# A change to a kernel

A Trainium2 kernel in Tile for eight cores. Each change is traced through the code before it is run; then its result is given, and at the end why.

## The inputs

From the reference program:

~~~python
D_MODEL = 1024
BATCH = 1
SEQ = 256
DEPTH = 1
HEAD_DIM = 64
HEADS_DIFF = 4
HEADS_MOBA = 8
N_HEADS_TOTAL = HEADS_DIFF + HEADS_MOBA
DIFF_WIDTH = HEADS_DIFF * 2 * HEAD_DIM
MOBA_WIDTH = HEADS_MOBA * HEAD_DIM
MIX_WIDTH = DIFF_WIDTH + MOBA_WIDTH
IN_PROJ_WIDTH = 3 * MIX_WIDTH
DIFF_Q_BLOCK = 128
MOBA_BLOCK = 256
MOBA_TOPK = 3
MOBA_Q_CHUNK = 16
NUM_BUCKETS = 32
MAX_DISTANCE = 2048
N_GROUPS = 4
EXPERTS_PER_GROUP = 8
N_EXPERTS = N_GROUPS * EXPERTS_PER_GROUP
EXPERTS_PER_TOKEN = 2
EXPERT_HIDDEN = 256
DISPATCH_CHUNK = 256
RMS_EPS = 1e-6
NEG_INF = -1e30
kernel_name = 'hybrid_diffattn_moba_hier_moe'
_drawn_inputs = setup_float32
def setup_float32(seed: int = 0) -> dict:
    key = jax.random.key(0)
    ks = jax.random.split(key, 20)
    f32 = jnp.float32
    def nrm(k, shape, scale):
        return jax.random.normal(k, shape, f32) * scale
    def gain(k, shape):
        return 1.0 + 0.05 * jax.random.normal(k, shape, f32)
    return {
        'x': nrm(ks[0], (BATCH, SEQ, D_MODEL), 1.0),
        'norm1_g': gain(ks[1], (DEPTH, D_MODEL)),
        'w_in': nrm(ks[2], (DEPTH, D_MODEL, IN_PROJ_WIDTH), D_MODEL ** -0.5),
        'diff_q_g': gain(ks[3], (DEPTH, HEAD_DIM)),
        'diff_k_g': gain(ks[4], (DEPTH, HEAD_DIM)),
        'lambda_q1': nrm(ks[5], (DEPTH, HEAD_DIM), 0.1),
        'lambda_k1': nrm(ks[6], (DEPTH, HEAD_DIM), 0.1),
        'lambda_q2': nrm(ks[7], (DEPTH, HEAD_DIM), 0.1),
        'lambda_k2': nrm(ks[8], (DEPTH, HEAD_DIM), 0.1),
        'diff_sub_g': gain(ks[9], (DEPTH, 2 * HEAD_DIM)),
        'moba_q_g': gain(ks[10], (DEPTH, HEAD_DIM)),
        'moba_k_g': gain(ks[11], (DEPTH, HEAD_DIM)),
        'rel_bias': nrm(ks[12], (NUM_BUCKETS, N_HEADS_TOTAL), 0.5),
        'w_out': nrm(ks[13], (DEPTH, MIX_WIDTH, D_MODEL), MIX_WIDTH ** -0.5),
        'norm2_g': gain(ks[14], (DEPTH, D_MODEL)),
        'router_group': nrm(ks[15], (DEPTH, D_MODEL, N_GROUPS), D_MODEL ** -0.5),
        'router_expert': nrm(ks[16], (DEPTH, N_GROUPS, D_MODEL, EXPERTS_PER_GROUP), D_MODEL ** -0.5),
        'w_gate': nrm(ks[17], (DEPTH, N_EXPERTS, D_MODEL, EXPERT_HIDDEN), D_MODEL ** -0.5),
        'w_up': nrm(ks[18], (DEPTH, N_EXPERTS, D_MODEL, EXPERT_HIDDEN), D_MODEL ** -0.5),
        'w_down': nrm(ks[19], (DEPTH, N_EXPERTS, EXPERT_HIDDEN, D_MODEL), EXPERT_HIDDEN ** -0.5),
    }
def setup_float32(seed=0):
    import zlib
    import numpy as np
    out = dict(_drawn_inputs(seed))
    spreads = {}
    factors = {'lambda_q1': 8.0, 'moba_q_g': 3.675, 'moba_k_g': 3.434}
    for name, (base, spread) in spreads.items():
        noise = np.random.default_rng([zlib.crc32(name.encode()), seed]).standard_normal(out[name].shape)
        drawn = base * np.exp(spread * noise) if base else spread * noise
        out[name] = __import__('jax').numpy.asarray(drawn.astype(out[name].dtype))
    for name, factor in factors.items():
        out[name] = (out[name] * factor).astype(out[name].dtype)
    return out
def setup_inputs():
    return {k: jnp.asarray(v).astype(jnp.bfloat16) for k, v in setup_float32(0).items()}
~~~

## The kernel

This version passes the check below.

~~~python
import contextlib
import math
import numpy as np
from concourse import bass, mybir
from concourse.masks import make_identity
F32 = mybir.dt.float32
F16 = mybir.dt.float16
BF16 = mybir.dt.bfloat16
ACT = mybir.ActivationFunctionType
ALU = mybir.AluOpType
AX = mybir.AxisListType
N_CORES = 8
TOK = 256
D = 1024
KT = 8
SLOTS = 32
CAP = 32
EPL = 4
EPS = 1e-6
NEG = -1e30
LAMBDA_INIT = 0.8 - 0.6 * math.exp(0.0)
ALL = ("core_a", "core_b", "hbm")
def input_shard_spec():
    return {
        "w_in": (None, None, "core_a"),
        "w_gate": (None, ALL, None, None),
        "w_up": (None, ALL, None, None),
        "w_down": (None, ALL, None, None),
    }
def _t5_bucket(n):
    n = np.maximum(n, 0)
    nf = np.maximum(n, 1).astype(np.float32)
    large = 16 + (np.log(nf / np.float32(16)) / np.float32(math.log(2048 / 16)) * np.float32(16)).astype(np.int32)
    return np.where(n < 16, n, np.minimum(large, 31))
def _bucket_onehot():
    b = np.zeros((33, 384), np.float16)
    dist = 255 - np.arange(384)
    bk = _t5_bucket(dist)
    for j in range(32):
        b[j] = (bk == j) & (dist >= 0)
    b[32] = dist < 0
    return b
P_ISD, P_NISD, P_EXPO, P_ISD8, P_NISD8, P_END = 0, 1, 2, 3, 4, 5
def _core_table():
    t = np.zeros((N_CORES, 128, P_END), np.float32)
    for c in range(N_CORES):
        isd = 1.0 if c < 4 else 0.0
        t[c, :, P_ISD] = isd
        t[c, :, P_NISD] = 1.0 - isd
        t[c, :, P_EXPO] = -0.5 * isd
        t[c, :, P_ISD8] = 0.125 * isd
        t[c, :, P_NISD8] = 0.125 * (1.0 - isd)
    return t.reshape(N_CORES * 128, P_END)
def kernel(tc, ins, outs):
    nc = tc.nc
    out = outs[0]
    group = [list(range(N_CORES))]
    x, w_in, w_out = ins["x"], ins["w_in"], ins["w_out"]
    oh33_d = nc.inline_tensor(_bucket_onehot(), name="const_oh")
    core_d = nc.inline_tensor(_core_table(), name="core_table")
    with (
        tc.sbuf_pool(name="sb", bufs=1) as sb,
        tc.psum_pool(name="pj", bufs=1) as pj,
        tc.psum_pool(name="ps", bufs=7) as ps,
        tc.manual_schedule(),
        contextlib.ExitStack() as stack,
    ):
        T2 = range(2)
        def one(name, shape=(128, 512), dt=F32):
            return ps.tile(list(shape), dt, name=name, tag="b")
        def mm(o, l, r, first, last=True):
            nc.tensor.matmul(o, l, r, start=first, stop=last, skip_group_check=True)
        idt = sb.tile([128, 128], F16, name="idt")
        blkt = sb.tile([128, 128], F16, name="blkt")
        trit = sb.tile([128, 128], F16, name="trit")
        jmt = sb.tile([128, 128], F16, name="jmt")
        iot = sb.tile([128, SLOTS], F16, name="iot")
        oh33 = sb.tile([33, 384], F16, name="oh33")
        ctab = sb.tile([128, P_END], F32, name="ctab")
        xt = sb.tile([128, 2, D], BF16, name="xt")
        win = sb.tile([128, 3, KT, 128], BF16, name="win")
        rb = sb.tile([33, 12], BF16, name="rb")
        g1 = sb.tile([128, 8], BF16, name="g1")
        g2 = sb.tile([128, 8], BF16, name="g2")
        gq4 = sb.tile([128, 4], BF16, name="gq4")
        subg = sb.tile([128, 1], BF16, name="subg")
        lamt = sb.tile([1, 4, 64], BF16, name="lamt")
        g2r = sb.tile([8, 128], BF16, name="g2r")
        g2f = sb.tile([128, 8], F32, name="g2f")
        rtE = sb.tile([128, 4, 64], BF16, name="rtE")
        rtG = sb.tile([128, 8, 4], BF16, name="rtG")
        wout = sb.tile([128, KT, 128], BF16, name="wout")
        wor = sb.tile([128, D], BF16, name="wor")
        dz = sb.tile([128, 512], BF16, name="dz")
        nc.vector.memset(dz[:], 0.0)
        extra = sb.tile([128, 2, D], BF16, name="extra")
        nc.vector.memset(extra[:], 0.0)
        identb = sb.tile([128, 128], BF16, name="identb")[:]
        lam_names = ["lambda_q1", "lambda_q2", "lambda_k1", "lambda_k2"]
        gq_names = ["diff_q_g", "diff_k_g", "moba_q_g", "moba_k_g"]
        wv = w_in[0].rearrange("(p k) (s c) -> s p k c", p=128, s=3)
        nc.sync.dma_start(out=xt[:, 0], in_=x[0, 0:128, :])
        pid_a = nc.scalar.partition_id()
        nc.sync.dma_start(out=g1[:], in_=ins["norm1_g"][0].rearrange("(p k) -> p k", k=8))
        nc.sync.dma_start(out=xt[:, 1], in_=x[0, 128:256, :])
        nc.gpsimd.memset(rb[:], NEG)
        nc.sync.dma_start(out=oh33[:], in_=oh33_d[:, :])
        nc.gpsimd.dma_start(out=rb[0:32, :], in_=ins["rel_bias"][:, :])
        make_identity(nc, identb)
        off_a = (pid_a % 4) * 128
        nc.scalar.dma_start(out=win[:, 0], in_=wv[0][:, :, bass.ds(off_a, 128)])
        nc.scalar.preload_act_table_set("natural_log_exp_and_others")
        pid_s = nc.sync.partition_id()
        off_s = (pid_s % 4) * 128
        my_cols = bass.ds(pid_s * 128, 128)
        nc.sync.dma_start(out=win[:, 1], in_=wv[1][:, :, bass.ds(off_s, 128)])
        nc.sync.dma_start(out=ctab[:], in_=core_d[my_cols, :])
        nc.sync.dma_start(out=win[:, 2], in_=wv[2][:, :, bass.ds(off_s, 128)])
        pid_v = nc.vector.partition_id()
        for i in range(4):
            nc.gpsimd.dma_start(out=gq4[:, i:i + 1], in_=bass.AP(tensor=ins[gq_names[i]], offset=0, ap=[[0, 2], [1, 64], [1, 1]]))
        for i in range(4):
            nc.gpsimd.dma_start(out=lamt[:, i], in_=ins[lam_names[i]][0:1, :])
        nc.gpsimd.dma_start(out=subg[:], in_=ins["diff_sub_g"][0].rearrange("(p o) -> p o", o=1))
        nc.gpsimd.dma_start(out=g2[:], in_=ins["norm2_g"][0].rearrange("(p k) -> p k", k=8))
        nc.gpsimd.memset(jmt[:], 0.0)
        nc.gpsimd.affine_select(out=jmt[:], in_=jmt[:], compare_op=ALU.not_equal, fill=1.0, base=-127, pattern=[[1, 128]], channel_multiplier=1)
        pid_g = nc.gpsimd.partition_id()
        ya_y = [sb.tile([128, 8, 128], F16, name=f"yall{t}") for t in T2]
        wpa = sb.tile([128, 8, 36], F16, name="wpa")
        ssa = [sb.tile([128, 8, 1], F32, name=f"ssa{t}") for t in T2]
        x1a = [sb.tile([128, 8, 128], F16, name=f"x1a{t}") for t in T2]
        ya0 = sb.tile([128, 8, 2, 64], BF16, name="ya0")
        fa0 = sb.tile([128, 2, 8, 64], BF16, name="fa0")
        ya = [sb.tile([128, 8, 64], BF16, name=f"ya1{t}") for t in T2]
        fa = [sb.tile([128, 8, 64], BF16, name=f"fa1{t}") for t in T2]
        bufs = [b[:] for b in [wout, wpa, ya0, fa0] + ssa + ya_y + x1a + ya + fa]
        cc = stack.enter_context(tc.collective(replica_groups=group, shared_outs=bufs, sems=14))
        sems = list(cc.sems)
        def gather_to(dst, src):
            s = sems.pop()
            cc.remote_dma_broadcast_einops(dst, src, remote_sem=s, repeat="R p f -> S p R f")
            return s, dst
        def scatter_to(dst, src):
            s = sems.pop()
            cc.remote_dma_broadcast_einops(dst, src, remote_sem=s, rearrange="R p S c -> S p R c")
            return s, dst
        def arrive(h):
            cc.wait_inc(h[0], 16, acquire=[h[1]])
        junkp = pj.tile([128, 512], F32, name="junkp", tag="j")
        lamp = junkp[:, 448:450]
        def warm(n, cols=448):
            for _ in range(n):
                nc.tensor.matmul(junkp[:, 0:cols], dz[:, 0:128], dz[:, 0:cols], start=True, stop=True)
        ones = sb.tile([128, 128], F16, name="ones")
        nc.vector.memset(ones[:], 1.0)
        qz = sb.tile([128, 2, TOK], F16, name="qz")
        nc.vector.memset(qz[:], 0.0)
        ve = sb.tile([128, 2, 2, 129], F16, name="ve")
        nc.vector.memset(ve[:, :, :, 128:129], 1.0)
        onef = sb.tile([1, 128], F32, name="onef")
        nc.vector.memset(onef[:], 1.0)
        eps = sb.tile([128, 1], F32, name="eps")
        nc.vector.memset(eps[:], EPS)
        eps128 = sb.tile([128, 1], F32, name="eps128")
        nc.vector.memset(eps128[:], 128 * EPS)
        nc.vector.memset(blkt[:], 0.0)
        for i in T2:
            nc.vector.memset(blkt[64 * i:64 * i + 64, 64 * i:64 * i + 64], 1.0 / 64)
        nc.vector.tensor_copy(idt[:], identb)
        ident, blk = idt[:], blkt[:]
        tri, jmat, iota = trit[:], jmt[:], iot[:]
        warm(5)
        xv = xt[:].rearrange("p t (c k) -> p t k c", k=8)
        hT = sb.tile([128, KT, TOK], F16, name="hT")
        xT = sb.tile([128, 2, KT, 128], BF16, name="xT")
        ss1 = sb.tile([128, 2], F32, name="ss1")
        junk = sb.tile([128, D], F32, name="junk")
        g1f = sb.tile([128, 8], F32, name="g1f")
        rb16 = sb.tile([33, 16], BF16, name="rb16")
        rb2 = sb.tile([33, 2], BF16, name="rb2")
        urow = sb.tile([2, 384], BF16, name="urow")
        bias = sb.tile([128, 2, 256], BF16, name="bias")
        tpd = [one(f"tpd{t}", (128, 5, 128), BF16) for t in T2]
        tpa = [one(f"tpa{t}", (128, 3, 128), BF16) for t in T2]
        def x_transposes(t):
            for k in range(5):
                nc.tensor.transpose(tpd[t][:, k], xv[:, t, k], identb)
            for k in range(3):
                nc.tensor.transpose(tpa[t][:, k], xv[:, t, 5 + k], identb)
        def x_gain(t):
            ts = slice(t * 128, (t + 1) * 128)
            nc.vector.tensor_tensor(hT[:, 0:5, ts], tpd[t][:], g1f[:, 0:5].unsqueeze(2).to_broadcast([128, 5, 128]), ALU.mult)
            for k in range(3):
                nc.scalar.activation(hT[:, 5 + k, ts], tpa[t][:, k], ACT.Copy, scale=g1f[:, 5 + k:6 + k])
        nc.scalar.activation(junk[:], xt[:, 0], ACT.Square, accum_out=ss1[:, 0:1])
        nc.vector.tensor_copy(g1f[:], g1[:])
        x_transposes(0)
        x_gain(0)
        nc.vector.tensor_copy(rb16[:, 0:8].rearrange("p (h j) -> p h j", j=2), rb[:, 0:4].unsqueeze(2).to_broadcast([33, 4, 2]))
        nc.vector.tensor_copy(rb16[:, 8:16], rb[:, 4:12])
        nc.vector.tensor_copy(rb2[:], rb16[:, bass.ds(pid_v * 2, 2)])
        x_transposes(1)
        x_gain(1)
        up = one("up", (2, 384))
        nc.tensor.matmul(up[:], rb2[:], oh33[:], start=True, stop=True)
        nc.scalar.activation(urow[:], up[:], ACT.Copy)
        junkd = sb.tile([128, D], F32, name="junkd")
        nc.vector.scalar_tensor_tensor(junkd[:], xt[:, 1], 1.0, xt[:, 1], ALU.mult, ALU.mult, accum_out=ss1[:, 1:2])
        for j in T2:
            row = urow[j:j + 1, :]
            windows = bass.AP(tensor=row.tensor, offset=row.offset, ap=[list(row.ap[0]), [1, 128], [1, 256]])
            nc.sync.dma_start(out=bias[:, j], in_=windows)
        nc.sync.dma_start(out=wor[:], in_=w_out[0, my_cols, :])
        nc.sync.dma_start(out=rtE[:].rearrange("p g (k e) -> p g k e", k=8), in_=ins["router_expert"][0].rearrange("g (p k) e -> p g k e", k=8))
        nc.sync.dma_start(out=rtG[:], in_=ins["router_group"][0].rearrange("(p k) g -> p k g", k=8))
        nc.sync.dma_start(out=g2r[:].rearrange("k (j c) -> k j c", j=2), in_=ins["norm2_g"][0].rearrange("(j k c) -> k j c", j=2, k=8))
        wgu, wd = [], []
        for e in range(EPL):
            wgu.append(sb.tile([128, KT, 2, 256], BF16, name=f"wgu{e}"))
            wd.append(sb.tile([128, 2, D], BF16, name=f"wd{e}"))
        pieces = []
        for e in range(EPL):
            for wi, nm in enumerate(("w_gate", "w_up")):
                for j in range(2):
                    src = ins[nm][0, e, j * 512:(j + 1) * 512, :].rearrange("(k c) f -> c k f", k=8)
                    pieces.append((wgu[e][64 * j:64 * j + 64, :, wi], src))
        for n in range(2):
            for e in range(EPL):
                src = ins["w_down"][0, e].rearrange("(m p) c -> p m c", p=128)
                w = 256 if (n, e) == (1, EPL - 1) else 512
                for c in range(n * 512, n * 512 + 512, w):
                    pieces.append((wd[e][:, :, c:c + w], src[:, :, c:c + w]))
        issued = []
        def load_pieces(n, after=None):
            for _ in range(n):
                o_, i_ = pieces[len(issued)]
                d = nc.sync.dma_start(out=o_, in_=i_)
                behind = [issued[-4]] if len(issued) >= 4 else []
                for b in behind + ([after] if after is not None else []):
                    tc.add_manual_dep(d.ins, b.ins.name, mybir.DependencyInfo(mybir.DependencyClass.Sync, mybir.DependencyReason.DATA), reason="pace weight loads")
                issued.append(d)
        load_pieces(9)
        vmask = sb.tile([128, 2, 128], F32, name="vmask")
        lprod = sb.tile([1, 2, 64], F32, name="lprod")
        lsum = sb.tile([1, 2], F32, name="lsum")
        lexp = sb.tile([128, 2], F32, name="lexp")
        nlam = sb.tile([128, 3], F32, name="nlam")
        lr1 = sb.tile([128, 2], F32, name="lr1")
        rs1 = sb.tile([128, 2], F32, name="rs1")
        ub = sb.tile([128, 2], BF16, name="ub")
        gm1 = sb.tile([128, 1], F32, name="gm1")
        gm2 = sb.tile([128, 1], F32, name="gm2")
        gqk = sb.tile([128, 1], F32, name="gqk")
        ygain = sb.tile([128, 1], F32, name="ygain")
        sq = sb.tile([128, 2, TOK], BF16, name="sq")
        rsq = sb.tile([128, 2, TOK], F32, name="rsq")
        kn = sb.tile([128, TOK], F16, name="kn")
        rg = sb.tile([128, KT, 36], F16, name="rg")
        nc.vector.tensor_scalar(ub[:], ss1[:], EPS / D, EPS * EPS, ALU.mult, ALU.add)
        for t in T2:
            nc.vector.tensor_copy(xT[:, t, 0:5], tpd[t][:])
        for t in T2:
            nc.vector.tensor_copy(xT[:, t, 5:8], tpa[t][:])
        qp = one("qp", (128, TOK))
        for k in range(KT):
            nc.tensor.matmul(qp[:], win[:, 0, k], hT[:, k], start=(k == 0), stop=(k == KT - 1))
        nc.scalar.activation(sq[:, 0], qp[:], ACT.Square)
        kp = one("kp", (128, TOK))
        for k in range(6):
            nc.tensor.matmul(kp[:], win[:, 1, k], hT[:, k], start=(k == 0), stop=False)
        msq = one("msq", (128, TOK))
        for t in T2:
            mm(msq[:, t * 128:(t + 1) * 128], ub[:, t:t + 1].to_broadcast([128, 128]), ident, t == 0)
        mm(msq[:], blk, sq[:, 0], False)
        for k in range(6, KT):
            nc.tensor.matmul(kp[:], win[:, 1, k], hT[:, k], start=False, stop=(k == KT - 1))
        nc.scalar.activation(rsq[:, 0], msq[:], ACT.Ln)
        nc.scalar.activation(rsq[:, 0], rsq[:, 0], ACT.Exp, scale=-0.5)
        nc.vector.tensor_tensor(gm1[:], gq4[:, 0:1], gq4[:, 1:2], ALU.mult)
        nc.vector.tensor_tensor(gm2[:], gq4[:, 2:3], gq4[:, 3:4], ALU.mult)
        nc.vector.tensor_scalar(gm1[:], gm1[:], ctab[:, P_ISD8:P_ISD8 + 1], None, ALU.mult)
        nc.vector.scalar_tensor_tensor(gqk[:], gm2[:], ctab[:, P_NISD8:P_NISD8 + 1], gm1[:], ALU.mult, ALU.add)
        msk = one("msk", (128, TOK))
        for t in T2:
            mm(msk[:, t * 128:(t + 1) * 128], ub[:, t:t + 1].to_broadcast([128, 128]), ident, t == 0)
        nc.scalar.activation(sq[:, 1], kp[:], ACT.Square)
        mm(msk[:], blk, sq[:, 1], False)
        for j in T2:
            p0 = 64 * j
            nc.vector.scalar_tensor_tensor(qz[p0:p0 + 64, j], qp[p0:p0 + 64], gqk[p0:p0 + 64], rsq[p0:p0 + 64, 0], ALU.mult, ALU.mult)
        nc.scalar.activation(rsq[:, 1], msk[:], ACT.Ln)
        nc.scalar.activation(rsq[:, 1], rsq[:, 1], ACT.Exp, scale=-0.5)
        nc.scalar.activation(lr1[:], ss1[:], ACT.Ln, bias=eps[:], scale=1.0 / D)
        nc.scalar.activation(rs1[:], lr1[:], ACT.Exp, scale=-0.5)
        nc.vector.tensor_tensor(kn[:], kp[:], rsq[:, 1], ALU.mult)
        nc.gpsimd.memset(vmask[:], 1.0)
        nc.gpsimd.tensor_copy(vmask[:, 0, 64:128], ctab[:, P_ISD:P_ISD + 1].to_broadcast([128, 64]))
        nc.gpsimd.tensor_copy(vmask[:, 1, 0:64], ctab[:, P_ISD:P_ISD + 1].to_broadcast([128, 64]))
        nc.gpsimd.tensor_tensor(lprod[:], lamt[:, 0:2], lamt[:, 2:4], ALU.mult)
        lj = sb.tile([1, 2, 64], F32, name="lj")
        for i in T2:
            nc.scalar.activation(lj[:, i], lprod[:, i], ACT.Copy, accum_out=lsum[:, i:i + 1])
        nc.gpsimd.tensor_tensor(
            rg[:, :, 0:32].rearrange("p k (g e) -> p k g e", g=4), rtE[:].rearrange("p g (k e) -> p k g e", k=8),
            g2[:].unsqueeze(2).unsqueeze(3).to_broadcast([128, 8, 4, 8]), ALU.mult)
        nc.gpsimd.tensor_tensor(rg[:, :, 32:36], rtG[:], g2[:].unsqueeze(2).to_broadcast([128, 8, 4]), ALU.mult)
        nc.gpsimd.tensor_scalar(ygain[:], subg[:], (1.0 - LAMBDA_INIT) * math.sqrt(128.0), ctab[:, P_ISD:P_ISD + 1], ALU.mult, ALU.mult)
        nc.gpsimd.tensor_tensor(ygain[:], ygain[:], ctab[:, P_NISD:P_NISD + 1], ALU.add)
        ho = sems.pop()
        for j in T2:
            cc.remote_dma_broadcast_einops(
                wout[:, :, j * 64:(j + 1) * 64], wor[:, j * 512:(j + 1) * 512].rearrange("p (s c) -> p s c", s=8),
                remote_sem=ho, rearrange="R p S c -> S p R c")
        nc.gpsimd.memset(trit[:], 1.0)
        nc.gpsimd.affine_select(out=trit[:], in_=trit[:], compare_op=ALU.is_ge, fill=0.0, base=0, pattern=[[1, 128]], channel_multiplier=-1)
        nc.gpsimd.affine_select(out=trit[:], in_=trit[:], compare_op=ALU.not_equal, fill=-512.0, base=0, pattern=[[1, 128]], channel_multiplier=-1)
        nc.gpsimd.iota(iot[:], pattern=[[1, SLOTS]], base=-512, channel_multiplier=0, allow_small_or_imprecise_dtypes=True)
        vp = [one(f"vp{t}", (128, 128)) for t in T2]
        for t in T2:
            for k in range(KT):
                mm(vp[t][:], hT[:, k, t * 128:(t + 1) * 128], win[:, 2, k], k == 0, k == KT - 1)
        S0 = one("S0", (128, 2, 128))
        S1 = one("S1", (128, 2, 256))
        mm(S0[:], jmat, bias[:, :, 128:256], True)
        mm(S1[:], jmat, bias[:], True)
        ST0 = one("ST0", (128, 2, 128))
        for j in T2:
            mm(ST0[:, j], bias[:, j, 128:256], jmat, j == 0)
        for j in T2:
            mm(S0[:, j], qz[:, j, 0:128], kn[:, 0:128], False)
        for j in T2:
            mm(S1[:, j], qz[:, j, 128:256], kn[:], False)
        nmax = sb.tile([128, 2, 2], F16, name="nmax")
        nc.vector.scalar_tensor_tensor(ve[:, :, 0, 0:128], vp[0][:].unsqueeze(1).to_broadcast([128, 2, 128]), rs1[:, 0:1], vmask[:], ALU.mult, ALU.mult)
        nc.vector.tensor_reduce(nmax[:, 0], S0[:], AX.X, ALU.max, negate=True)
        nc.vector.tensor_reduce(nmax[:, 1], S1[:], AX.X, ALU.max, negate=True)
        ST1 = one("ST1", (128, 2, 2, 128))
        for j in T2:
            mm(ST0[:, j], kn[:, 0:128], qz[:, j, 0:128], False)
        for j in T2:
            for kt in T2:
                mm(ST1[:, j, kt], bias[:, j, kt * 128:(kt + 1) * 128], jmat, j == 0 and kt == 0)
        for j in T2:
            for kt in T2:
                mm(ST1[:, j, kt], kn[:, kt * 128:(kt + 1) * 128], qz[:, j, 128:256], False)
        for j in T2:
            mm(ST0[:, j], nmax[:, 0, j:j + 1].to_broadcast([128, 128]), ident, False)
        wtp = [one(f"wtp{i}", (128, 4, 128), BF16) for i in T2]
        worT = sb.tile([128, KT, 128], BF16, name="worT")
        worv = wor[:].rearrange("p (c k) -> p k c", k=8)
        for k in range(4):
            nc.tensor.transpose(wtp[0][:, k], worv[:, k], identb)
        for j in T2:
            mm(ST1[:, j], nmax[:, 1, j:j + 1].to_broadcast([128, 128]), ident.unsqueeze(1).to_broadcast([128, 2, 128]), False)
        for k in range(4):
            nc.tensor.transpose(wtp[1][:, k], worv[:, 4 + k], identb)
        E0 = sb.tile([128, 2, 128], F16, name="E0")
        E1 = sb.tile([128, 2, 2, 128], F16, name="E1")
        nc.scalar.activation(E0[:], ST0[:], ACT.Exp)
        nc.tensor.matmul(lamp, onef[:], lsum[:], start=True, stop=True)
        nc.scalar.activation(lexp[:], lamp, ACT.Exp)
        nc.gpsimd.tensor_scalar(nlam[:, 0:1], lexp[:, 1:2], lexp[:, 0:1], -LAMBDA_INIT, ALU.subtract, ALU.add)
        nc.gpsimd.tensor_scalar(nlam[:, 1:2], nlam[:, 0:1], ctab[:, P_ISD:P_ISD + 1], ctab[:, P_NISD:P_NISD + 1], ALU.mult, ALU.add)
        nc.scalar.activation(E1[:], ST1[:], ACT.Exp)
        nc.vector.scalar_tensor_tensor(ve[:, :, 1, 0:128], vp[1][:].unsqueeze(1).to_broadcast([128, 2, 128]), rs1[:, 1:2], vmask[:], ALU.mult, ALU.mult)
        nc.vector.tensor_copy(worT[:, 0:4], wtp[0][:])
        O = [[one(f"O{t}{j}", (128, 129)) for j in T2] for t in T2]
        for j in T2:
            mm(O[0][j][:], E0[:, j], ve[:, j, 0], True)
        warm(1)
        for j in T2:
            for kt in T2:
                mm(O[1][j][:], E1[:, j, kt], ve[:, j, kt], kt == 0)
        o0 = sb.tile([128, 2, 129], F32, name="o0")
        rinv = sb.tile([128, 2, 2], F32, name="rinv")
        ratio = sb.tile([128, 2], F32, name="ratio")
        ot = sb.tile([128, 2, 128], F32, name="ot")
        oj = sb.tile([128, 2, 128], F32, name="oj")
        oss = sb.tile([128, 2], F32, name="oss")
        yn = sb.tile([128, 2, 128], F16, name="yn")
        lo = sb.tile([128, 2], F32, name="lo")
        ro = sb.tile([128, 2], F32, name="ro")
        yT = sb.tile([128, 2, 128], F16, name="yT")
        Lp = [one(f"Lp{t}", (128, 36)) for t in T2]
        yps = [one(f"yps{t}", (128, 128), F16) for t in T2]
        wpp = one("wpp", (128, 36))
        wpm = sb.tile([128, 36], F16, name="wpm")
        def sub_norm(t):
            nc.vector.reciprocal(rinv[:, t, 1:2], O[t][1][:, 128:129])
            nc.vector.scalar_tensor_tensor(ratio[:, t:t + 1], o0[:, t, 128:129], nlam[:, 1:2], rinv[:, t, 1:2], ALU.mult, ALU.mult)
            nc.vector.scalar_tensor_tensor(ot[:, t], O[t][1][:, 0:128], ratio[:, t:t + 1], o0[:, t, 0:128], ALU.mult, ALU.add)
            nc.vector.reciprocal(rinv[:, t, 0:1], o0[:, t, 128:129])
            nc.vector.scalar_tensor_tensor(oj[:, t], ot[:, t], rinv[:, t, 0:1], ot[:, t], ALU.mult, ALU.mult, accum_out=oss[:, t:t + 1])
            nc.scalar.activation(lo[:, t:t + 1], oss[:, t:t + 1], ACT.Ln, bias=eps128[:], scale=rinv[:, t, 0:1])
            nc.scalar.activation(ro[:, t:t + 1], lo[:, t:t + 1], ACT.Exp, scale=ctab[:, P_EXPO:P_EXPO + 1])
        def y_out(t):
            nc.vector.tensor_scalar(yn[:, t], ot[:, t], ro[:, t:t + 1], rinv[:, t, 0:1], ALU.mult, ALU.mult)
            nc.tensor.transpose(yps[t][:], yn[:, t], ident)
            return nc.vector.tensor_scalar(yT[:, t], yps[t][:], ygain[:], None, ALU.mult)
        nc.scalar.activation(o0[:, 0], O[0][0][:], ACT.Copy)
        nc.scalar.activation(o0[:, 1], O[1][0][:], ACT.Copy)
        nc.scalar.activation(worT[:, 4:8], wtp[1][:], ACT.Copy)
        sub_norm(0)
        sub_norm(1)
        for t in T2:
            for k in range(KT):
                mm(Lp[t][:], xT[:, t, k], rg[:, k], k == 0)
        for k in range(KT):
            nc.tensor.matmul(wpp[:], worT[:, k], rg[:, k], start=(k == 0), stop=(k == KT - 1))
        nc.vector.tensor_copy(wpm[:], wpp[:])
        warm(5)
        y_out(0)
        warm(2)
        y_done = y_out(1)
        g2p = one("g2p", (128, 8), BF16)
        nc.tensor.transpose(g2p[:], g2r[:], identb[0:8, 0:8])
        nc.scalar.activation(g2f[:], g2p[:], ACT.Copy)
        warm(3)
        load_pieces(2, y_done)
        hy = [gather_to(ya_y[0][:], yT[:, 0])]
        hw = gather_to(wpa[:], wpm[:])
        hy.append(gather_to(ya_y[1][:], yT[:, 1]))
        xs = sb.tile([128, 2, 128], BF16, name="xs")
        nc.vector.tensor_copy(xs[:].rearrange("p t (j c) -> p t j c", j=2), xt[:].rearrange("p t (j c) -> p t j c", j=2)[:, :, :, bass.ds(pid_v * 64, 64)])
        zt = [one(f"zt{t}", (128, 128)) for t in T2]
        for t in T2:
            mm(zt[t][:], identb, xs[:, t], True)
        x1s = sb.tile([128, 2, 128], F32, name="x1s")
        x1m = sb.tile([128, 2, 128], F16, name="x1m")
        ssm = sb.tile([128, 2], F32, name="ssm")
        gm = sb.tile([128, 2], F32, name="gm")
        pen = sb.tile([128, 2, 4], F32, name="pen")
        me = sb.tile([128, 2, 32], F32, name="me")
        v8 = sb.tile([128, 2, 8], F32, name="v8")
        M = sb.tile([128, 2, EPL], F16, name="M")
        L = sb.tile([128, 2, 4], F32, name="L")
        ss2 = sb.tile([128, 2], F32, name="ss2")
        lr2 = sb.tile([128, 2], F32, name="lr2")
        rs2 = sb.tile([128, 2], F32, name="rs2")
        oh = sb.tile([128, 2, EPL, SLOTS], F16, name="oh")
        ohs = sb.tile([128, 2, EPL, SLOTS], F16, name="ohs")
        pps = [one(f"pps{t}", (128, 1 + t, EPL)) for t in T2]
        hx, hs = [], []
        def z_of(t):
            for r in range(8):
                mm(zt[t][:], ya_y[t][:, r], wout[:, r], False)
        def logits_of(t):
            for r in range(8):
                mm(Lp[t][:], ya_y[t][:, r], wpa[:, r], False)
        def send(t):
            nc.scalar.activation(oj[:, t], zt[t][:], ACT.Square, accum_out=ssm[:, t:t + 1])
            hs.append(gather_to(ssa[t][:], ssm[:, t:t + 1]))
            d = nc.scalar.activation(x1m[:, t], zt[t][:], ACT.Copy)
            hx.append(gather_to(x1a[t][:], x1m[:, t]))
            nc.scalar.activation(x1s[:, t], zt[t][:], ACT.Copy)
            return d
        def r_mask(t):
            nc.vector.tensor_reduce(gm[:, t:t + 1], Lp[t][:, 32:36], AX.X, ALU.max)
            nc.vector.tensor_scalar(pen[:, t], Lp[t][:, 32:36], gm[:, t:t + 1], NEG, ALU.is_lt, ALU.mult)
            nc.vector.tensor_tensor(
                me[:, t].rearrange("p (g e) -> p g e", g=4), Lp[t][:, 0:32].rearrange("p (g e) -> p g e", g=4),
                pen[:, t].unsqueeze(2).to_broadcast([128, 4, 8]), ALU.add)
        def r_top(t):
            nc.vector.max(v8[:, t], me[:, t])
            nc.vector.tensor_scalar(M[:, t], me[:, t, bass.ds(pid_v * EPL, EPL)], v8[:, t, 1:2], None, ALU.is_ge)
        def r_rs(t):
            nc.scalar.activation(ssj[:], ssa[t][:].rearrange("p r o -> p (r o)"), ACT.Copy, accum_out=ss2[:, t:t + 1])
            nc.scalar.activation(lr2[:, t:t + 1], ss2[:, t:t + 1], ACT.Ln, bias=eps[:], scale=1.0 / D)
            nc.scalar.activation(rs2[:, t:t + 1], lr2[:, t:t + 1], ACT.Exp, scale=-0.5)
        def r_slots(t):
            nc.vector.tensor_tensor(
                oh[:, t], iota.unsqueeze(1).to_broadcast([128, EPL, SLOTS]),
                pps[t][:, 0].unsqueeze(2).to_broadcast([128, EPL, SLOTS]), ALU.is_equal)
        def r_scale(t):
            nc.vector.tensor_scalar(ohs[:, t], oh[:, t], rs2[:, t:t + 1], None, ALU.mult)
        ssj = sb.tile([128, 8], F32, name="ssj")
        cc.wait_inc(ho, 32, acquire=[wout[:]])
        arrive(hy[0])
        z_of(0)
        send(0)
        arrive(hw)
        logits_of(0)
        r_mask(0)
        r_top(0)
        arrive(hy[1])
        logits_of(1)
        r_mask(1)
        z_of(1)
        x1_done = send(1)
        r_top(1)
        load_pieces(len(pieces) - len(issued), x1_done)
        mm(pps[0][:, 0], tri, M[:, 0], True)
        warm(3)
        mm(pps[1][:, 0], ones[:], M[:, 0], True)
        mm(pps[1][:, 0], tri, M[:, 1], False)
        for t in T2:
            mm(pps[1][:, 1], ones[:], M[:, t], False)
        arrive(hs[0])
        r_rs(0)
        r_slots(0)
        r_scale(0)
        r_slots(1)
        for t in T2:
            nc.scalar.activation(L[:, t], Lp[t][:, 32:36], ACT.Copy)
        arrive(hs[1])
        r_rs(1)
        r_scale(1)
        nc.scalar.preload_act_table_set("silu_and_others")
        warm(10, 96)
        xsel = sb.tile([128, KT, EPL * SLOTS], F16, name="xsel")
        gps = [one(f"gp{j}", (128, 2, EPL * SLOTS)) for j in range(4)]
        for t in T2:
            arrive(hx[t])
            for j in range(8):
                mm(gps[j // 2][:, j % 2], x1a[t][:, j], ohs[:, t].rearrange("p e s -> p (e s)"), t == 0 and j % 2 == 0)
        for j in range(4):
            if j < 3:
                nc.vector.tensor_tensor(xsel[:, 2 * j:2 * j + 2], gps[j][:], g2f[:, 2 * j:2 * j + 2].unsqueeze(2).to_broadcast([128, 2, EPL * SLOTS]), ALU.mult)
            else:
                for i in T2:
                    nc.scalar.activation(xsel[:, 2 * j + i], gps[j][:, i], ACT.Copy, scale=g2f[:, 2 * j + i:2 * j + i + 1])
        ppsS = sb.tile([128, 2, EPL], F32, name="ppsS")
        cint = sb.tile([128, 1], mybir.dt.int32, name="cint")
        for t in T2:
            nc.scalar.activation(ppsS[:, t], pps[t][:, 0], ACT.Copy)
        nc.vector.tensor_reduce(cint[:], pps[1][:, 1], AX.X, ALU.max)
        zg = sb.tile([128, 2, 4], F32, name="zg")
        za = sb.tile([128, 2, 4], F32, name="za")
        zl = sb.tile([128, 2, EPL], F32, name="zl")
        v12 = sb.tile([128, 2], F32, name="v12")
        gsum = sb.tile([128, 2], F32, name="gsum")
        rd = sb.tile([128, 2], F32, name="rd")
        wt = sb.tile([128, 2, EPL], F16, name="wt")
        rs2b = rs2[:].unsqueeze(2).to_broadcast([128, 2, 4])
        nc.gpsimd.tensor_tensor(v12[:], v8[:, :, 0], v8[:, :, 1], ALU.add)
        nc.gpsimd.tensor_tensor(zg[:], L[:], gm[:].unsqueeze(2).to_broadcast([128, 2, 4]), ALU.subtract)
        nc.gpsimd.tensor_scalar(zl[:], me[:, :, bass.ds(pid_g * EPL, EPL)], 2.0, None, ALU.mult)
        nc.gpsimd.tensor_tensor(zl[:], zl[:], v12[:].unsqueeze(2).to_broadcast([128, 2, EPL]), ALU.subtract)
        nc.gpsimd.tensor_tensor(zg[:], zg[:], rs2b, ALU.mult)
        nc.gpsimd.tensor_tensor(zl[:], zl[:], rs2b, ALU.mult)
        nc.scalar.activation(zg[:], zg[:], ACT.Tanh, scale=0.5)
        nc.scalar.activation(zl[:], zl[:], ACT.Tanh, scale=0.5)
        nc.vector.tensor_scalar(za[:], zg[:], -1.0, 1.0, ALU.mult, ALU.add)
        nc.vector.reciprocal(za[:], za[:])
        nc.vector.scalar_tensor_tensor(zg[:], zg[:], 1.0, za[:], ALU.add, ALU.mult)
        nc.vector.tensor_reduce(gsum[:], zg[:], AX.X, ALU.add)
        nc.vector.reciprocal(rd[:], gsum[:])
        nc.vector.scalar_tensor_tensor(zl[:], zl[:], 1.0, rd[:].unsqueeze(2).to_broadcast([128, 2, EPL]), ALU.add, ALU.mult)
        nc.vector.tensor_scalar(wt[:], zl[:], 0.5, None, ALU.mult)
        ohw = sb.tile([128, 2, EPL, SLOTS], F16, name="ohw")
        cw = sb.tile([128, 2, 128], F16, name="cw")
        for t in T2:
            nc.vector.tensor_tensor(ohw[:, t], oh[:, t], wt[:, t].unsqueeze(2).to_broadcast([128, EPL, SLOTS]), ALU.mult)
        osel = sb.tile([128, D], BF16, name="osel")
        hids = []
        def up_gate(e):
            gu = one(f"gu{e}", (128, 4, SLOTS))
            for k2 in range(0, KT, 2):
                for wi in T2:
                    for m in T2:
                        for k in (k2, k2 + 1):
                            mm(gu[:, wi * 2 + m], wgu[e][:, k, wi, m * 128:(m + 1) * 128], xsel[:, k, e * SLOTS:(e + 1) * SLOTS], wi == 0 and m == 0 and k == 0)
            sg = sb.tile([128, 2, SLOTS], F32, name=f"sg{e}")
            hid = sb.tile([128, 2, SLOTS], BF16, name=f"hid{e}")
            nc.scalar.activation(sg[:], gu[:, 0:2], ACT.Silu)
            nc.vector.tensor_tensor(hid[:], gu[:, 2:4], sg[:], ALU.mult)
            hids.append(hid)
        def overflow():
            wtx = sb.tile([128, 2, EPL], F32, name="wtx")
            dg = sb.tile([128, 2, 128], F16, name="dg")
            xf = sb.tile([128, KT, TOK], F16, name="xf")
            hidT = sb.tile([128, EPL, 2, 2, 128], BF16, name="hidT")
            nc.vector.scalar_tensor_tensor(wtx[:], ppsS[:], float(CAP - 512), wt[:], ALU.is_ge, ALU.mult)
            nc.vector.scalar_tensor_tensor(wtx[:], ppsS[:], -128.0, wtx[:], ALU.is_lt, ALU.mult)
            for t in T2:
                nc.vector.tensor_scalar(dg[:, t], ident, rs2[:, t:t + 1], None, ALU.mult)
            for j in range(4):
                xp = one(f"xp{j}", (128, 2, TOK))
                for i in T2:
                    for t in T2:
                        mm(xp[:, i, t * 128:(t + 1) * 128], x1a[t][:, 2 * j + i], dg[:, t], t == 0 and i == 0)
                nc.vector.tensor_tensor(xf[:, 2 * j:2 * j + 2], xp[:], g2f[:, 2 * j:2 * j + 2].unsqueeze(2).to_broadcast([128, 2, TOK]), ALU.mult)
            for e in range(EPL):
                ht = one(f"oht{e}", (128, 2, 2, 128), BF16)
                for t in T2:
                    gu = one(f"ogu{e}{t}", (128, 2, 256))
                    for k in range(KT):
                        mm(gu[:], xf[:, k, t * 128:(t + 1) * 128], wgu[e][:, k], k == 0)
                    sg = sb.tile([128, 256], F32, name=f"osg{e}{t}")
                    hid = sb.tile([128, 256], BF16, name=f"ohid{e}{t}")
                    nc.scalar.activation(sg[:], gu[:, 0], ACT.Silu)
                    nc.vector.scalar_tensor_tensor(hid[:], gu[:, 1], wtx[:, t, e:e + 1], sg[:], ALU.mult, ALU.mult)
                    for m in T2:
                        nc.tensor.transpose(ht[:, t, m], hid[:, m * 128:(m + 1) * 128], identb)
                nc.vector.tensor_copy(hidT[:, e], ht[:])
            for t in T2:
                for n in T2:
                    dps = one(f"od{t}{n}")
                    for e in range(EPL):
                        for m in T2:
                            mm(dps[:], hidT[:, e, t, m], wd[e][:, m, n * 512:(n + 1) * 512], e == 0 and m == 0)
                    nc.vector.tensor_copy(extra[:, t, n * 512:(n + 1) * 512], dps[:])
        up_gate(0)
        up_gate(1)
        warm(4)
        count = nc.values_load(cint[0:1, 0:1], engines=[mybir.EngineType.PE, mybir.EngineType.Activation, mybir.EngineType.DVE], min_val=0, max_val=TOK)
        with tc.If(count > CAP):
            overflow()
        cwp = one("cwp", (128, 2, 128), F16)
        for t in T2:
            nc.tensor.transpose(cwp[:, t], ohw[:, t].rearrange("p e s -> p (e s)"), ident)
        nc.vector.tensor_copy(cw[:], cwp[:])
        up_gate(2)
        up_gate(3)
        ym0 = sb.tile([128, 8, 2, 64], BF16, name="ym0")
        ym1 = sb.tile([128, 2, 512], BF16, name="ym1")
        def down(dps, e, c0, w):
            p = slice(SLOTS * e, SLOTS * e + SLOTS)
            for m in T2:
                mm(dps[p], hids[e][:, m], wd[e][:, m, c0:c0 + w], m == 0, m == 1)
        def combine(name, t, c0, w):
            cps = one(name, (128, w))
            mm(cps[:], identb, extra[:, t, c0:c0 + w], True, False)
            return cps
        def add_slots(cps, t, c0, w):
            mm(cps[:], cw[:, t], osel[:, c0:c0 + w], False)
        dn0 = [one(f"dn0{h}", (128, 256)) for h in T2]
        for e in range(EPL):
            for h in T2:
                down(dn0[h], e, 256 * h, 256)
        nc.vector.tensor_copy(osel[:, 0:256], dn0[0][:])
        nc.scalar.activation(osel[:, 256:512], dn0[1][:], ACT.Copy)
        c0 = [one("c00"), combine("c10", 1, 0, 512)]
        mm(c0[0][:], cw[:, 0], osel[:, 0:512], True)
        add_slots(c0[1], 1, 0, 512)
        nc.vector.tensor_tensor(ym0[:, :, 0], c0[0][:].rearrange("p (s c) -> p s c", s=8), extra[:, 0, 0:512].rearrange("p (s c) -> p s c", s=8), ALU.add)
        nc.scalar.activation(ym0[:, :, 1], c0[1][:].rearrange("p (s c) -> p s c", s=8), ACT.Copy)
        h0 = sems.pop()
        cc.remote_dma_broadcast_einops(ya0[:], ym0[:], remote_sem=h0, rearrange="R p S t c -> S p R t c")
        dn1 = [one(f"dn1{h}", (128, 256)) for h in T2]
        for e in range(EPL):
            for h in T2:
                down(dn1[h], e, 512 + 256 * h, 256)
        nc.vector.tensor_copy(osel[:, 512:768], dn1[0][:])
        nc.scalar.activation(osel[:, 768:1024], dn1[1][:], ACT.Copy)
        c1 = [[one(f"c{t}10", (128, 256)), combine(f"c{t}11", t, 768, 256)] for t in T2]
        for t in T2:
            mm(c1[t][0][:], cw[:, t], osel[:, 512:768], True)
            add_slots(c1[t][1], t, 768, 256)
            nc.vector.tensor_tensor(ym1[:, t, 0:256], c1[t][0][:], extra[:, t, 512:768], ALU.add)
            nc.scalar.activation(ym1[:, t, 256:512], c1[t][1][:], ACT.Copy)
        ha = [scatter_to(ya[t][:], ym1[:, t].rearrange("p (s c) -> p s c", s=8)) for t in T2]
        fin0 = sb.tile([128, 2, 64], BF16, name="fin0")
        fin1 = sb.tile([128, 2, 64], BF16, name="fin1")
        fps0 = one("fps0", (128, 128))
        cc.wait_inc(h0, 16, acquire=[ya0[:]])
        for r in range(8):
            mm(fps0[:], identb, ya0[:, r].rearrange("p t c -> p (t c)"), r == 0)
        nc.vector.tensor_tensor(fin0[:], fps0[:].rearrange("p (t c) -> p t c", t=2), x1s[:, :, 0:64], ALU.add)
        h0 = sems.pop()
        cc.remote_dma_broadcast_einops(fa0[:], fin0[:], remote_sem=h0, repeat="R p t c -> S p t R c")
        warm(3)
        hf = []
        for t in T2:
            fps = one(f"fps1{t}", (128, 64))
            arrive(ha[t])
            for r in range(8):
                mm(fps[:], identb, ya[t][:, r], r == 0)
            nc.vector.tensor_tensor(fin1[:, t], fps[:], x1s[:, t, 64:128], ALU.add)
            hf.append(gather_to(fa[t][:], fin1[:, t]))
        cc.wait_inc(h0, 16, acquire=[fa0[:]])
        for t, q in ((0, nc.sync), (1, nc.scalar)):
            q.dma_start(out=out[0, t * 128:(t + 1) * 128, 0:512], in_=fa0[:, t].rearrange("p r c -> p (r c)"))
        for t, q in ((0, nc.sync), (1, nc.scalar)):
            arrive(hf[t])
            q.dma_start(out=out[0, t * 128:(t + 1) * 128, 512:1024], in_=fa[t][:].rearrange("p r c -> p (r c)"))
~~~

## The check

Each version is built for the chip and then run in the instruction-level simulator with its race detector on. The run must end, and the outputs must be finite and agree with the reference within bounds. A version can fail by a data race, a semaphore race, a deadlock, NaN or inf, wrong values, a read of memory that it has not written, or a refusal by the build. The simulator fills memory that was never written with NaN and refuses most reads of bytes that still belong to an earlier tile. Tile gives a tile its slot at its first write; tiles of one tag take their slots in the order in which the code first writes them, while other ready work may be reordered; a deadlock over slots is found when the kernel is built. The race detector takes semaphore waits and drains, with what follows from them, as order. Queue order serves between TensorE's matmuls and transposes, except in the row-tile case below; on another engine it does not order a compute instruction's write after an earlier compute instruction's read, whatever the distance. It also counts as data races, when nothing orders them, two engines on one PSUM bank and 32-partition quadrant, reads included; two matmuls from different row tiles of one tiling mode into one bank and quadrant; and two Pool instructions in which different Q7 cores both read or both write the same 16 partitions, the cores being counted from each operand's start partition. A wait on an engine's compute instruction covers its earlier compute instructions. Most reads of SBUF or PSUM bytes last written under another tensor's name are refused, padding included.

## Change 1, to the kernel above

~~~diff
--- before.py
+++ after.py
@@ -14,7 +14,7 @@
 D = 1024
 KT = 8
 SLOTS = 32
-CAP = 32
+CAP = 8
 EPL = 4
 EPS = 1e-6
 NEG = -1e30
@@ -316,6 +316,7 @@
         nc.gpsimd.affine_select(out=trit[:], in_=trit[:], compare_op=ALU.is_ge, fill=0.0, base=0, pattern=[[1, 128]], channel_multiplier=-1)
         nc.gpsimd.affine_select(out=trit[:], in_=trit[:], compare_op=ALU.not_equal, fill=-512.0, base=0, pattern=[[1, 128]], channel_multiplier=-1)
         nc.gpsimd.iota(iot[:], pattern=[[1, SLOTS]], base=-512, channel_multiplier=0, allow_small_or_imprecise_dtypes=True)
+        nc.gpsimd.memset(iot[:, CAP:SLOTS], -30000.0)
         vp = [one(f"vp{t}", (128, 128)) for t in T2]
         for t in T2:
             for k in range(KT):
@@ -507,7 +508,7 @@
         r_rs(1)
         r_scale(1)
         nc.scalar.preload_act_table_set("silu_and_others")
-        warm(10, 96)
+        warm(2)
         xsel = sb.tile([128, KT, EPL * SLOTS], F16, name="xsel")
         gps = [one(f"gp{j}", (128, 2, EPL * SLOTS)) for j in range(4)]
         for t in T2:
@@ -553,72 +554,85 @@
         for t in T2:
             nc.vector.tensor_tensor(ohw[:, t], oh[:, t], wt[:, t].unsqueeze(2).to_broadcast([128, EPL, SLOTS]), ALU.mult)
         osel = sb.tile([128, D], BF16, name="osel")
-        hids = []
-        def up_gate(e):
-            gu = one(f"gu{e}", (128, 4, SLOTS))
-            for k2 in range(0, KT, 2):
-                for wi in T2:
-                    for m in T2:
-                        for k in (k2, k2 + 1):
-                            mm(gu[:, wi * 2 + m], wgu[e][:, k, wi, m * 128:(m + 1) * 128], xsel[:, k, e * SLOTS:(e + 1) * SLOTS], wi == 0 and m == 0 and k == 0)
-            sg = sb.tile([128, 2, SLOTS], F32, name=f"sg{e}")
-            hid = sb.tile([128, 2, SLOTS], BF16, name=f"hid{e}")
-            nc.scalar.activation(sg[:], gu[:, 0:2], ACT.Silu)
-            nc.vector.tensor_tensor(hid[:], gu[:, 2:4], sg[:], ALU.mult)
-            hids.append(hid)
+        gu = one("gu", (128, 2, 256))
+        sg = sb.tile([128, 256], F32, name="sg")
+        hid = sb.tile([128, 256], BF16, name="hid")
+        hidT = sb.tile([128, 2, 128], BF16, name="hidT")
+        def up_gate(k, e, wi, nw):
+            p = slice(SLOTS * e, SLOTS * e + SLOTS)
+            mm(gu[p, wi:wi + nw], xsel[:, k, p], wgu[e][:, k, wi:wi + nw], k == 0 and wi == 0)
+        def silu(p):
+            nc.scalar.activation(sg[p], gu[p, 0], ACT.Silu)
+        def hidden(p):
+            nc.vector.tensor_tensor(hid[p], gu[p, 1], sg[p], ALU.mult)
+        def transpose(p):
+            ht = one(f"ht{p.start}", (128, 2, p.stop - p.start), BF16)
+            for m in T2:
+                nc.tensor.transpose(ht[:, m], hid[p, m * 128:(m + 1) * 128], identb[p, p])
+            nc.vector.tensor_copy(hidT[:, :, p], ht[:])
         def overflow():
             wtx = sb.tile([128, 2, EPL], F32, name="wtx")
             dg = sb.tile([128, 2, 128], F16, name="dg")
             xf = sb.tile([128, KT, TOK], F16, name="xf")
-            hidT = sb.tile([128, EPL, 2, 2, 128], BF16, name="hidT")
+            hidX = sb.tile([128, EPL, 2, 2, 128], BF16, name="hidX")
             nc.vector.scalar_tensor_tensor(wtx[:], ppsS[:], float(CAP - 512), wt[:], ALU.is_ge, ALU.mult)
             nc.vector.scalar_tensor_tensor(wtx[:], ppsS[:], -128.0, wtx[:], ALU.is_lt, ALU.mult)
             for t in T2:
                 nc.vector.tensor_scalar(dg[:, t], ident, rs2[:, t:t + 1], None, ALU.mult)
+            banks = [one(f"ob{i}") for i in range(4)]
+            ht = one("oht", (128, 2, 2, 128), BF16)
             for j in range(4):
-                xp = one(f"xp{j}", (128, 2, TOK))
+                xp = banks[j][:].rearrange("p (i c) -> p i c", i=2)
                 for i in T2:
                     for t in T2:
                         mm(xp[:, i, t * 128:(t + 1) * 128], x1a[t][:, 2 * j + i], dg[:, t], t == 0 and i == 0)
-                nc.vector.tensor_tensor(xf[:, 2 * j:2 * j + 2], xp[:], g2f[:, 2 * j:2 * j + 2].unsqueeze(2).to_broadcast([128, 2, TOK]), ALU.mult)
+                nc.vector.tensor_tensor(xf[:, 2 * j:2 * j + 2], xp, g2f[:, 2 * j:2 * j + 2].unsqueeze(2).to_broadcast([128, 2, TOK]), ALU.mult)
             for e in range(EPL):
-                ht = one(f"oht{e}", (128, 2, 2, 128), BF16)
                 for t in T2:
-                    gu = one(f"ogu{e}{t}", (128, 2, 256))
+                    og = banks[(2 * e + t) % 4][:].rearrange("p (i c) -> p i c", i=2)
                     for k in range(KT):
-                        mm(gu[:], xf[:, k, t * 128:(t + 1) * 128], wgu[e][:, k], k == 0)
-                    sg = sb.tile([128, 256], F32, name=f"osg{e}{t}")
-                    hid = sb.tile([128, 256], BF16, name=f"ohid{e}{t}")
-                    nc.scalar.activation(sg[:], gu[:, 0], ACT.Silu)
-                    nc.vector.scalar_tensor_tensor(hid[:], gu[:, 1], wtx[:, t, e:e + 1], sg[:], ALU.mult, ALU.mult)
+                        mm(og, xf[:, k, t * 128:(t + 1) * 128], wgu[e][:, k], k == 0)
+                    osg = sb.tile([128, 256], F32, name=f"osg{e}{t}")
+                    ohid = sb.tile([128, 256], BF16, name=f"ohid{e}{t}")
+                    nc.scalar.activation(osg[:], og[:, 0], ACT.Silu)
+                    nc.vector.scalar_tensor_tensor(ohid[:], og[:, 1], wtx[:, t, e:e + 1], osg[:], ALU.mult, ALU.mult)
                     for m in T2:
-                        nc.tensor.transpose(ht[:, t, m], hid[:, m * 128:(m + 1) * 128], identb)
-                nc.vector.tensor_copy(hidT[:, e], ht[:])
+                        nc.tensor.transpose(ht[:, t, m], ohid[:, m * 128:(m + 1) * 128], identb)
+                nc.vector.tensor_copy(hidX[:, e], ht[:])
             for t in T2:
                 for n in T2:
-                    dps = one(f"od{t}{n}")
+                    dps = banks[2 * t + n]
                     for e in range(EPL):
                         for m in T2:
-                            mm(dps[:], hidT[:, e, t, m], wd[e][:, m, n * 512:(n + 1) * 512], e == 0 and m == 0)
+                            mm(dps[:], hidX[:, e, t, m], wd[e][:, m, n * 512:(n + 1) * 512], e == 0 and m == 0)
                     nc.vector.tensor_copy(extra[:, t, n * 512:(n + 1) * 512], dps[:])
-        up_gate(0)
-        up_gate(1)
-        warm(4)
+        most, last = slice(0, 3 * SLOTS), slice(3 * SLOTS, 4 * SLOTS)
+        for k in range(KT):
+            for e in range(3):
+                up_gate(k, e, 0, 2)
+        silu(most)
+        hidden(most)
+        for k in range(KT):
+            up_gate(k, 3, 0, 1)
+        silu(last)
         count = nc.values_load(cint[0:1, 0:1], engines=[mybir.EngineType.PE, mybir.EngineType.Activation, mybir.EngineType.DVE], min_val=0, max_val=TOK)
         with tc.If(count > CAP):
             overflow()
+        transpose(most)
         cwp = one("cwp", (128, 2, 128), F16)
         for t in T2:
             nc.tensor.transpose(cwp[:, t], ohw[:, t].rearrange("p e s -> p (e s)"), ident)
         nc.vector.tensor_copy(cw[:], cwp[:])
-        up_gate(2)
-        up_gate(3)
+        for k in range(KT):
+            up_gate(k, 3, 1, 1)
+        hidden(last)
+        transpose(last)
         ym0 = sb.tile([128, 8, 2, 64], BF16, name="ym0")
         ym1 = sb.tile([128, 2, 512], BF16, name="ym1")
         def down(dps, e, c0, w):
             p = slice(SLOTS * e, SLOTS * e + SLOTS)
             for m in T2:
-                mm(dps[p], hids[e][:, m], wd[e][:, m, c0:c0 + w], m == 0, m == 1)
+                mm(dps[p], hidT[:, m, p], wd[e][:, m, c0:c0 + w], m == 0, m == 1)
         def combine(name, t, c0, w):
             cps = one(name, (128, w))
             mm(cps[:], identb, extra[:, t, c0:c0 + w], True, False)
~~~

### Trace

1. Hunks in order.
- `CAP` goes from 32 to 8. It feeds the new memset, `wtx` and the `tc.If` test.
- A Pool memset is added on `iot[:, 8:32]`.
- `warm(10, 96)` becomes `warm(2)`, writing `junkp` columns 0:448.
- `up_gate` is turned round. Slots become output partitions of one PSUM tile `gu` [128,2,256] F32, with new `sg`, `hid`, `hidT` and transposes through `ht0` and `ht96`.
- `overflow` takes four fixed banks `ob0..3` and one `oht`; its names become `hidX`, `osg`, `ohid`.
- Call order: experts 0-2, half of expert 3, the If, the transposes, then the rest of expert 3.
- `down` reads `hidT[:, m, p]`.

2. Is -30000 safe in `iot`? In F16 the spacing near it is 16, and 30000/16 = 1875, so it is exact. `pps` is -512+rank for a chosen token (`trit` holds -512 on the diagonal and 1 above it) and rank ≥ 0 otherwise. Ranks 0..7 match -512..-505. Nothing equals -30000, so slots 8..31 of each expert have zero columns in `oh`. The iota and the memset both start at partition 0, so each Q7 core rewrites its own 16 partitions. The only reader, `r_slots` on VectorE, follows in the code and gets its dependency from Tile.

3. Does overflow now run? 256 tokens with two experts each over 32 experts average 16 per expert. `cint` is the largest of a core's four counts, so `count > 8` is nearly certain on every core. The block is thus truly exercised and its arithmetic matters.

4. Overflow weights. `wtx` = (ppsS >= -504)·wt, then (ppsS < -128)·wtx. Rank 7 gives -505, excluded and held by a slot; rank 8 gives -504, included. Unchosen tokens are ≥ 0 and fall to zero. For t=1, `pps[1][:, 0]` adds `ones`·M0 before `tri`·M1, so ranks continue across the halves. Slots and overflow split the tokens without gap or overlap.

5. Overflow data. `xp` is 2·256 fp32 = 2 KiB, one bank. The start flag is set only at i=0, t=0, and the other three writes find clear bits and overwrite. `xf` gets the same `g2f` gain as `xsel`. `og` for e=0,t=0 uses bank 0, e=0,t=1 bank 1, e=1,t=1 bank 3, e=3,t=1 bank (6+1)%4 = 3. Each starts at k=0, and reuse follows ACT and DVE reads of the same tile, which Tile tracks. ACT reads `og[:, 0]` and DVE reads `og[:, 1]` in one bank: does this collide? DVE takes `osg` as an operand, which ACT writes, so the reads are ordered. `oht` is 1 KiB and rewritten per e after the copy into `hidX`. `dps` uses banks 0..3 and `extra` receives the sums. `combine` and the later adds read `extra` after the If.

6. The main `gu`. For k=0, e=0: stationary `xsel[:, 0, 0:32]` [128,32], moving [128,512], output partitions 0:32, one full bank. For e=2 the output is 64:96. The start flag sits at k=0 for each expert. The Trainium skill's PSUM page states that such a start clears bits over the bank times the written 32-partition quadrants, so interleaving experts does not clear one another. All have K=128, so there is one row tile; only column tiles differ.

7. Expert 3 splits. wi=0 starts at k=0 and clears quadrant 3 for the whole bank, then sets columns 0:255. After the If, wi=1 at k=0 has start False. Does it add to stale data? Columns 256:511 still have clear bits, so k=0 overwrites and k=1..7 accumulate. Overflow writes other live tiles, and `gu` keeps its slot because `hidden(last)` reads it later.

8. Bank sharing on `gu`. `silu(most)` and `hidden(most)` read quadrants 0-2, and the TensorE matmuls that follow them in the code write quadrant 3: different quadrants. `silu(last)` on ACT reads quadrant 3 column half 0, and wi=1 writes quadrant 3 half 1: the bytes are disjoint but the bank and quadrant are the same. Tile's bank tracking orders any two-engine pair in one bank of one tensor, so the write waits for the read. `hidden(last)` then follows the last matmul.

9. Transposes. `transpose(most)`: `hid[0:96, 128 columns]` and `identb[0:96, 0:96]` give `ht0[:, m]` [128,96]. m=1 begins at byte 192, a multiple of 4, with an even run, so 2-byte pairs stay aligned. `transpose(last)`: operands at partitions 96:128 for both, row tile 96, result [128,32] with m=1 at byte 64. Is start 96 legal? The skill's TensorE page allows row positions 0/32/64/96 that match the operands. `ht96` holds only row-tile-96 writes, and it is a separate live tile from `ht0`, or a slot taken after release. So two row tiles do not meet in a bank unordered.

10. `hidT` writers: columns 0:96 from `ht0`, 96:128 from `ht96`, both before `down`. `hidT[:, m, p]` is [128,32], the shape `hids[e][:, m]` had, and its values match: hidden index m·128+partition, slot column. Empty slots have `xsel` = 0, so silu(0)·0 = 0: finite and written.

11. PSUM slots, seven. When `gu` is first written, `pps` readers (`ppsS`, `cint`) and the `xsel` readers of `gps` stand earlier in the code. During overflow: `gu` 1 + `ob` 4 + `oht` 1 = 6. After: `gu`, `ht0`, `cwp`, `ht96`, then `dn0` two = 6 even if none were released, and their readers stand before `c10` and `c00`. No cycle appears.

12. Leftovers. `sg`, `hid` and `hidT` add 2 KiB per partition, while four `sg{e}`/`hid{e}` pairs (1.5 KiB) go. VectorE's `hidden` has one PSUM and one SBUF input. `warm(2)` keeps off `lamp` columns 448:450, whose reader is far earlier. Removed hunks contain no collective waits; `arrive(hx[t])` remains before `x1a` is used. The F16 stationary against BF16 moving pair was already in overflow.

13. Weighing: no fault found. The riskiest new access is the expert-3 wi=1 accumulation into the bank ACT has just read, closed for values by `k == 0 and wi == 0` clearing the quadrant once, and for the bank by Tile's ordering. Residual doubt lies in the If block now being run and the row-96 transpose. The forecast is a pass.

Verdict before the run: it passes the check (chance of passing: 82 in 100).

### Result

The version passed the check.

## Why change 1 passed

A near version deadlocked:

~~~text
concourse.bass_interp.DeadlockException: Deadlock detected!
Tile xp0_758 (needed by I-749, BassTileConditionalBlock from kernel.py::618) is waiting for a slot of tag 'b' of pool 'ps' (bufs=7); only 1 of that tag's slots is held (by gu_698), but this control-flow block can't start until as many are free as its body uses.
If the tiles on a line above must be live at the same time, raise bufs= for their tag or give some of them another tag.
Core 0, ins I-951, InstMatmult from kernel.py::571 deadlocked waiting for instruction I-941, InstMatmult from kernel.py::72 to start in instruction I-951
[cut]
~~~

From that version to this one:

~~~diff
--- before.py
+++ after.py
@@ -580,16 +580,17 @@
             for t in T2:
                 nc.vector.tensor_scalar(dg[:, t], ident, rs2[:, t:t + 1], None, ALU.mult)
+            banks = [one(f"ob{i}") for i in range(4)]
+            ht = one("oht", (128, 2, 2, 128), BF16)
             for j in range(4):
-                xp = one(f"xp{j}", (128, 2, TOK))
+                xp = banks[j][:].rearrange("p (i c) -> p i c", i=2)
                 for i in T2:
                     for t in T2:
                         mm(xp[:, i, t * 128:(t + 1) * 128], x1a[t][:, 2 * j + i], dg[:, t], t == 0 and i == 0)
-                nc.vector.tensor_tensor(xf[:, 2 * j:2 * j + 2], xp[:], g2f[:, 2 * j:2 * j + 2].unsqueeze(2).to_broadcast([128, 2, TOK]), ALU.mult)
+                nc.vector.tensor_tensor(xf[:, 2 * j:2 * j + 2], xp, g2f[:, 2 * j:2 * j + 2].unsqueeze(2).to_broadcast([128, 2, TOK]), ALU.mult)
             for e in range(EPL):
-                ht = one(f"oht{e}", (128, 2, 2, 128), BF16)
                 for t in T2:
-                    og = one(f"ogu{e}{t}", (128, 2, 256))
+                    og = banks[(2 * e + t) % 4][:].rearrange("p (i c) -> p i c", i=2)
                     for k in range(KT):
-                        mm(og[:], xf[:, k, t * 128:(t + 1) * 128], wgu[e][:, k], k == 0)
+                        mm(og, xf[:, k, t * 128:(t + 1) * 128], wgu[e][:, k], k == 0)
                     osg = sb.tile([128, 256], F32, name=f"osg{e}{t}")
                     ohid = sb.tile([128, 256], BF16, name=f"ohid{e}{t}")
@@ -601,5 +602,5 @@
             for t in T2:
                 for n in T2:
-                    dps = one(f"od{t}{n}")
+                    dps = banks[2 * t + n]
                     for e in range(EPL):
                         for m in T2:
~~~

The place most easily broken is the slot count at `with tc.If(count > CAP)`. One `gu` tile now spans the If: `up_gate(k, 3, 1, 1)` writes it and `hidden(last)` reads it afterwards, so one of the seven slots of tag "b" stays held.

The deciding rule comes from the message: the block "can't start until as many are free as its body uses". The near version's body made `xp{j}` (4), `oht{e}` (4), `ogu{e}{t}` (8) and `od{t}{n}` (4), 20 tiles. The message shows one slot held "by gu_698", leaving six free, and with six free the block still could not start, so its body counted for all seven. `gu` could be released only by instructions after the block, so the build found a cycle and no program existed.

This version allocates once, `banks = [one(f"ob{i}") for i in range(4)]` and one `oht`. The products take views of those, and `dps = banks[2 * t + n]` reuses them. The body uses five slots; with `gu` that is six of seven.

The kernel before change 1 had a many-tile body too. Both its earlier gate tiles, from `up_gate(0)` and `up_gate(1)`, had their last readers before the If, so none of those spanned it.

The trace in hindsight. The forecast was right. Step 11 decided it: "`gu` 1 + `ob` 4 + `oht` 1 = 6" recounts to six of seven. It did not state that the block needs its slots free together before it starts, but its sum satisfies that rule. Step 13 ranked another access as riskiest.

Step 3's "nearly certain on every core" is an estimate from the mean of 16, not printed data. The pass settles, for the checker, the doubts of step 13 about the row-96 transpose and the expert-3 accumulation; the chip is not run.

To carry over. When a change keeps a PSUM tile live across a Tile If, add the slots that the If body uses to the tiles held over it and compare with bufs for that tag; reusing a few tiles inside the body lowers that count.
